# A change to a kernel

A Trainium2 kernel in Tile for eight cores. Each change is traced through the code before it is run; then its result is given, and at the end why.

## The inputs

From the reference program:

~~~python
D_MODEL = 1024
BATCH = 1
SEQ = 512
DEPTH = 1
CHUNK = 64
D_SC = D_MODEL
SC_WIDTH = 3
D_CF = D_MODEL
CF_WIDTH = 31
D_POOL = D_MODEL
POOL_WINDOWS = (2, 4, 8, 16)
N_POOL_GROUPS = len(POOL_WINDOWS)
POOL_GROUP = D_POOL // N_POOL_GROUPS
N_BRANCHES = 3
SPLITS = np.cumsum([D_SC, D_SC, D_SC, D_CF, D_CF, D_POOL]).tolist()
IN_COLS = 3 * D_SC + 2 * D_CF + D_POOL + N_BRANCHES * D_MODEL
N_EXPERTS = 32
TOP_K = 4
D_FF = D_MODEL
SWIGLU_LIMIT = 7.0
SWIGLU_ALPHA = 1.702
EXPERT_BLOCK = 128
NORM_EPS = 1e-6
LN_EPS = 1e-5
N_MOD = 6
kernel_name = "hybrid_conv_pool_moe_streaming_block"
_drawn_inputs = setup_float32
def setup_float32(seed: int = 0) -> dict:
    key = jax.random.key(0)
    ks = jax.random.split(key, 32)
    f32 = jnp.float32
    d = D_MODEL
    def nrm(k, shape, scale):
        return jax.random.normal(k, shape, f32) * scale
    def gain(k, shape):
        return 1.0 + 0.05 * jax.random.normal(k, shape, f32)
    return {
        "x": nrm(ks[0], (BATCH, SEQ, d), 1.0),
        "c": nrm(ks[1], (BATCH, d), 1.0),
        "ada_w": nrm(ks[2], (DEPTH, d, N_MOD * d), 0.5 * d ** -0.5),
        "ada_b": nrm(ks[3], (DEPTH, N_MOD * d), 0.01),
        "mix_pre_g": gain(ks[4], (DEPTH, d)),
        "mix_post_g": gain(ks[5], (DEPTH, d)),
        "w_in": nrm(ks[6], (DEPTH, d, IN_COLS), d ** -0.5),
        "sc_conv": nrm(ks[7], (DEPTH, SC_WIDTH, D_SC), SC_WIDTH ** -0.5),
        "sc_out": nrm(ks[8], (DEPTH, D_SC, d), D_SC ** -0.5),
        "cf_conv": nrm(ks[9], (DEPTH, CF_WIDTH, D_CF), CF_WIDTH ** -0.5),
        "cf_conv_b": nrm(ks[10], (DEPTH, D_CF), 0.01),
        "cf_ln_g": gain(ks[11], (DEPTH, D_CF)),
        "cf_ln_b": nrm(ks[12], (DEPTH, D_CF), 0.01),
        "cf_out": nrm(ks[13], (DEPTH, D_CF, d), D_CF ** -0.5),
        "cf_out_b": nrm(ks[14], (DEPTH, d), 0.01),
        "pool_w": nrm(ks[15], (DEPTH, N_POOL_GROUPS, POOL_GROUP, POOL_GROUP), POOL_GROUP ** -0.5),
        "pool_scale": gain(ks[16], (DEPTH, d)),
        "w_o": nrm(ks[17], (DEPTH, d, d), d ** -0.5),
        "moe_pre_g": gain(ks[18], (DEPTH, d)),
        "moe_post_g": gain(ks[19], (DEPTH, d)),
        "w_router": nrm(ks[20], (DEPTH, d, N_EXPERTS), d ** -0.5),
        "b_router": nrm(ks[21], (DEPTH, N_EXPERTS), 0.01),
        "w_gu": nrm(ks[22], (DEPTH, N_EXPERTS, d, 2 * D_FF), d ** -0.5),
        "b_gu": nrm(ks[23], (DEPTH, N_EXPERTS, 2 * D_FF), 0.01),
        "w_down": nrm(ks[24], (DEPTH, N_EXPERTS, D_FF, d), D_FF ** -0.5),
        "b_down": nrm(ks[25], (DEPTH, N_EXPERTS, d), 0.01),
    }
def setup_float32(seed=0):
    import zlib
    import numpy as np
    out = dict(_drawn_inputs(seed))
    spreads = {}
    factors = {'cf_conv_b': 6.347,
     'cf_ln_g': 4.029,
     'cf_ln_b': 8.0,
     'cf_out_b': 8.0,
     'pool_scale': 2.89,
     'moe_post_g': 3.995,
     'b_router': 3.721,
     'b_gu': 8.0,
     'b_down': 8.0}
    for name, (base, spread) in spreads.items():
        noise = np.random.default_rng([zlib.crc32(name.encode()), seed]).standard_normal(out[name].shape)
        drawn = base * np.exp(spread * noise) if base else spread * noise
        out[name] = __import__('jax').numpy.asarray(drawn.astype(out[name].dtype))
    for name, factor in factors.items():
        out[name] = (out[name] * factor).astype(out[name].dtype)
    return out
def setup_inputs():
    return {k: jnp.asarray(v).astype(jnp.bfloat16) for k, v in setup_float32(0).items()}
~~~

## The kernel

This version passes the check below. Parts that the changes do not touch are left out, as marked.

~~~python
import numpy as np
import concourse.bass as bass
import concourse.tile as tile
from concourse import mybir
AX = ("core_a", "core_b", "hbm")
BF = mybir.dt.bfloat16
F16 = mybir.dt.float16
F32 = mybir.dt.float32
I32 = mybir.dt.int32
ALU = mybir.AluOpType
AF = mybir.ActivationFunctionType
# ... lines 12 to 19 stand in the diff
        "ada_w": (None, AX, None),
        "sc_conv": (None, None, AX),
        "cf_conv": (None, None, AX),
        "cf_conv_b": (None, AX),
        "w_gu": (None, AX, None, None),
        "b_gu": (None, AX, None),
# ... lines 26 to 46 left out
def kernel(tc, ins, outs):
    nc = tc.nc
    G, SP = nc.gpsimd, nc.sync
    V, S, PE = (_InOrder(tc, e) for e in (nc.vector, nc.scalar, nc.tensor))
    out = outs[0]
    ctab = nc.inline_tensor(_core_table(), name="ctab")
    from contextlib import ExitStack
    with ExitStack() as es:
        cp = es.enter_context(tc.sbuf_pool(name="const", bufs=1))
        wp = es.enter_context(tc.sbuf_pool(name="wts", bufs=1))
        pp = es.enter_context(tc.psum_pool(name="ps", bufs=1))
        def mmps(name, dt=F32, shape=(128, 512)):
            return pp.tile(list(shape), dt, name=name, tag="mm", bufs=5)
        def smps(name, dt=F32, shape=(128, 512)):
            return pp.tile(list(shape), dt, name=name, tag="sm", bufs=2)
        K = 1024
        GU0, GU1, GU2, DN0, DN1, PH = 0, 32 * K, 64 * K, 96 * K, 112 * K, 128 * K
# ... lines 64 to 72 left out
        def warm(n):
            if not warm_ps:
                warm_ps.append(pp.tile([128, 512], F32, name="warm_ps", tag="warm", bufs=1))
                wsrc = cst("wsrc", [128, 512], BF)
                V.memset(wsrc[:], 0.0)
                warm_ps.append(wsrc)
            for _ in range(n):
                PE.matmul(warm_ps[0][:], lhsT=warm_ps[1][:, 0:128], rhs=warm_ps[1][:], start=True, stop=True)
        def rt(reg, name, shape, dt=F32):
            sz = int(np.prod(shape[1:])) * (2 if dt in (BF, F16) else 4)
            return wp.tile(list(shape), dt, name=name, offset=at(reg, sz))
        def cst(name, shape, dt=F32):
            return cp.tile(shape, dt, name=name)
        def tmp(name, shape=(128, 512), dt=F32, bufs=3):
            return cp.tile(list(shape), dt, name=name, tag="tmp%s%d" % (dt, int(np.prod(shape[1:]))), bufs=bufs)
        warm(10)
        pid_sp = SP.partition_id()
        pid_v = V.partition_id()
        prev = []
        def paced(dst, src, cost=1, limit=1.3e6):
            n = 2 * cost * int(np.prod(dst.shape))
            i = SP.dma_start(out=dst, in_=src)
            tot = n
            for j, (p, m) in enumerate(reversed(prev)):
                if tot + m > limit:
                    tc.add_manual_dep(i.ins, p.ins.name, mybir.DependencyInfo(mybir.DependencyClass.Sync, mybir.DependencyReason.DATA), reason="pace")
                    break
                tot += m
            prev.append((i, n))
        acc = rt("PH", "acc", [128, 4, 1024], F16)
        G.memset(acc[:], 0.0)
        hall = rt("PH", "hall", [128, 4, 1024], F16)
        x_sb = rt("GU0", "x_sb", [128, 4, 1024], BF)
        xn = rt("GU0", "xn", [128, 4, 1024], F16)
        dg = rt("GU0", "dg", [128, 34, 128], BF)
        ada = rt("DN0", "ada", [128, 2048], BF)
        ada2 = rt("DN0", "ada2", [128, 4096], BF)
        junk = rt("DN0", "junk", [128, 1024], F16)
        w_in = rt("GU1", "w_in", [128, 8, 9, 128], BF)
        hT = rt("GU1", "hT", [128, 8, 512], F16)
        eps6 = cst("eps6", [128, 1])
        V.memset(eps6[:], 1e-6)
        eps5 = cst("eps5", [128, 1])
        V.memset(eps5[:], 1e-5)
        dum = cst("dum", [128, 1])
        def preload(func, src):
# ... lines 119 to 138 stand in the diff
            for k in (0, 4):
                paced(w_in[:, k:k + 4, s, :], wv[:, k:k + 4, s, bass.ds(pid_sp, 1), :], cost=2)
# ... lines 141 to 154 stand in the diff
        pw = rt("PH", "pw", [128, 4, 2, 256], BF)
        cfo = wp.tile([128, 8, 1024], BF, name="cfo", offset=GU2)
        wo = wp.tile([128, 8, 1024], BF, name="wo", offset=GU2 + 16 * K)
        def wload(t, nm):
            for k in range(8):
                paced(t[:, k, :], ins[nm][0, k * 128:(k + 1) * 128, :])
        cob = rt("DN0", "cob", [1, 1024], BF)
        paced(cob[:], ins["cf_out_b"][:, :])
# ... lines 163 to 172 stand in the diff
            src = ins["w_gu"][0, e].rearrange("(k p) n -> p k n", p=128)
            for q in range(4):
                for c in (q * 256, 1024 + q * 256):
                    for k in (0, 4):
                        paced(t[:, k:k + 4, c:c + 256], src[:, k:k + 4, c:c + 256], limit=limit)
        def load_dn(e, limit=1.3e6):
            t = dn_t[e] = dn_t[e - 2] if e > 1 else wp.tile([128, 8, 1024], BF, name=f"dn{e}", offset=dn_off[e])
            for k in range(8):
                paced(t[:, k, :], ins["w_down"][0, e, k * 128:(k + 1) * 128, :], limit=limit)
        preload(AF.Sigmoid, eps6[:])
        identb = cst("identb", [128, 128], BF)
        onesm = cst("onesm", [128, 128], BF)
        ones1 = cst("ones1", [128, 128], BF)
        modr1 = cst("modr1", [128, 8, 16])
        modr2 = cst("modr2", [128, 8, 32])
        rc_sa = rt("PH", "rc_sa", [128, 8, 64], F16)
        rc_p = rt("PH", "rc_p", [128, 8, 64], F16)
        rc_v = rt("PH", "rc_v", [128, 8, 64], F16)
        rcg = rt("PH", "rcg", [128, 8, 3, 64], F16)
# ... lines 192 to 197 stand in the diff
            cc = cm.__enter__()
            ccs["cm"], ccs["cc"] = cm, cc
            ccs["sem"] = {id(o): r for o, r in zip(outs_, cc.sems)}
        def close_cc():
            ccs["cm"].__exit__(None, None, None)
        def exch(dst, src, mode, pattern, sizes=None):
# ... lines 204 to 210 stand in the diff
        sgc = cst("sgc", [128, 1])
        S.activation(out=sgc[:], in_=c_sb[:], func=AF.Sigmoid)
        preload(AF.Sqrt, sgc[:])
        ca = cst("ca", [128, 1], F16)
        V.tensor_tensor(out=ca[:], in0=c_sb[:], in1=sgc[:], op=ALU.mult)
        V.tensor_copy(out=identb[:], in_=identh)
        ssq = cst("ssq", [128, 4])
        srt = cst("srt", [128, 4])
        rst = cst("rst", [128, 4])
        def sq_act(b):
# ... lines 221 to 234 stand in the diff
        for j in range(16):
# ... lines 236 to 257 stand in the diff
        V.tensor_tensor(out=mod[:, 0:16], in0=mod[:, 0:16], in1=ada_b[:, 0:16], op=ALU.add)
        V.scalar_tensor_tensor(out=a1[:], in0=mod[:, 8:16], scalar=1.0, in1=vtA[:, 35:43], op0=ALU.add, op1=ALU.mult)
        for k in range(8):
            ps = mmps("ps_t", F16, (128, 512))
            for b in range(4):
                PE.transpose(ps[:, b * 128:(b + 1) * 128], xn[:, b, k * 128:(k + 1) * 128], identh)
            if k % 2 == 0:
                V.tensor_scalar(out=hT[:, k, :], in0=ps[:], scalar1=a1[:, k:k + 1], scalar2=mod[:, k:k + 1], op0=ALU.mult, op1=ALU.add)
            else:
                S.activation(out=hT[:, k, :], in_=ps[:], func=AF.Identity, scale=a1[:, k:k + 1], bias=mod[:, k:k + 1])
        def section(s):
            ps = mmps(f"ps_s{s}")
# ... lines 270 to 272 left out
        vpad = rt("GU1", "vpad", [128, 542], F16)
        V.memset(vpad[:, 0:30], 0.0)
        cxp = rt("GU1", "cxp", [128, 514], F16)
        V.memset(cxp[:, 0:2], 0.0)
        up_ = rt("GU0", "up_", [128, 528])
        V.memset(up_[:, 0:16], 0.0)
        s2 = rt("GU0", "s2", [128, 528])
        V.memset(s2[:, 0:16], 0.0)
        s4 = rt("GU0", "s4", [128, 528])
        V.memset(s4[:, 0:16], 0.0)
        ps_a = section(3)
        ps_g = section(4)
        sg = tmp("sg")
# ... lines 286 to 303 stand in the diff
        p_s = rt("GU1", "p_s", [128, 512], F16)
# ... lines 305 to 313 stand in the diff
        S.copy(out=c_s[:], in_=ps_c[:])
        ps_x = section(2)
        V.tensor_tensor(out=cxp[:, 2:514], in0=ps_x[:], in1=c_s[:], op=ALU.mult)
        ps_b = section(0)
        b_s = tmp("b_s")
        sqv = cp.tile([128, 8, 64], F16, name="sqv", tag="rsq", bufs=1)
        S.activation(out=sqv[:], in_=rc_v[:], func=AF.Square)
        S.copy(out=b_s[:], in_=ps_b[:])
        ps_st = smps("ps_st", shape=(128, 128))
        for k in range(8):
            PE.matmul(ps_st[:, 0:64], lhsT=onesm[:], rhs=rc_v[:, k, :], start=(k == 0), stop=(k == 7))
# ... lines 325 to 327 left out
        V.tensor_copy(out=mu[:], in_=ps_st[:])
        mu2 = cst("mu2", [128, 64])
        V.tensor_tensor(out=mu2[:], in0=mu[:, 0:64], in1=mu[:, 0:64], op=ALU.mult)
        var = cst("var", [128, 64])
        V.tensor_tensor(out=var[:], in0=mu[:, 64:128], in1=mu2[:], op=ALU.subtract)
        sln = cst("sln", [128, 64])
        S.activation(out=sln[:], in_=var[:], func=AF.Sqrt, bias=eps5[:])
# ... lines 335 to 339 left out
        V.tensor_tensor(out=z1[:].rearrange("p (k t) -> p k t", k=8), in0=rc_v[:], in1=mu[:, 0:64].unsqueeze(1).to_broadcast([128, 8, 64]), op=ALU.subtract)
        sa = rt("GU1", "sa", [128, 512], F16)
        V.tensor_tensor(out=sa[:], in0=ps_c3[:], in1=b_s[:], op=ALU.mult)
        exch(rc_sa, sa[:], "rearrange", "R p (S t) -> S p R t")
        ps = smps("ps_mod2", shape=(128, 32))
        for j in range(16, 48):
            PE.matmul(ps[:, j - 16:j - 15], lhsT=ada2[:, (j - 16) * 128:(j - 15) * 128], rhs=ca[:], start=True, stop=True)
        S.copy(out=modp2[:], in_=ps[:])
        exch(modr2, modp2[:], "repeat", "R p f -> S p R f")
        rln = cst("rln", [128, 64])
        V.reciprocal(out=rln[:], in_=sln[:])
        vtB = cst("vtB", [128, 120])
        ps = smps("ps_vB", BF, (128, 128))
        PE.transpose(ps[:, 0:120], vB[:], identb[0:120, 0:120])
        V.tensor_copy(out=vtB[:], in_=ps[:, 0:120])
# ... lines 355 to 358 left out
        def bc(v8, t=64):
            return v8.unsqueeze(2).to_broadcast([128, 8, t])
        def bt(v, t=64):
            return v.unsqueeze(1).to_broadcast([128, 8, t])
        def r3(t):
            return t[:].rearrange("p (k t) -> p k t", k=8)
        gt_s = [rt("PH", f"gt{i}", [128, 512], F16) for i in range(3)]
        def gate(i):
            ps = section(6 + i)
# ... lines 368 to 370 left out
        V.tensor_tensor(out=r3(z2), in0=r3(z1), in1=bt(rln[:]), op=ALU.mult)
        z4 = rt("PH", "z4", [128, 512])
        sz = tmp("sz")
        vn = rt("PH", "vn", [128, 8, 64], F16)
# ... lines 375 to 378 left out
        V.tensor_tensor(out=vn[:].rearrange("p k t -> p (k t)"), in0=z4[:], in1=sz[:], op=ALU.mult)
        gate(1)
        gate(2)
        def proj(w, rhs, name, brow=None):
            ps = mmps(name)
# ... lines 384 to 394 left out
        yc = tmp("yc")
        V.tensor_tensor(out=r3(yc), in0=r3(ps_yc), in1=bc(vec("pool_scale")), op=ALU.mult)
        xT = cst("xT", [128, 512])
        ps = smps("ps_xT", BF, (128, 512))
        for k in range(8):
            PE.transpose(ps[:, k * 64:(k + 1) * 64], xo[:, k * 128:(k + 1) * 128], identb[0:64, 0:64])
        S.copy(out=xT[:], in_=ps[:])
        V.tensor_reduce(out=mod[:, 16:48], in_=modr2[:].rearrange("p r f -> p f r"), axis=XY.X, op=ALU.add)
        V.tensor_tensor(out=mod[:, 16:48], in0=mod[:, 16:48], in1=ada_b[:, 16:48], op=ALU.add)
        gA = cst("gA", [128, 8])
        V.tensor_tensor(out=gA[:], in0=mod[:, 16:24], in1=vec("mix_post_g"), op=ALU.mult)
# ... lines 406 to 423 stand in the diff
        V.tensor_tensor(out=r3(base), in0=r3(yc), in1=rc_g[2], op=ALU.mult)
# ... lines 425 to 443 stand in the diff
            S.activation(out=s_[:], in_=p_[:], func=AF.Sqrt, bias=eps6[:])
# ... lines 445 to 459 stand in the diff
        h2T = cst("h2T", [128, 8, 64], F16)
        S.copy(out=h2T[:].rearrange("p k t -> p (k t)"), in_=t6[:])
# ... lines 462 to 493 stand in the diff
        load_gu(0)
        load_dn(0)
        load_gu(1)
        load_dn(1, 1e9)
        load_gu(2, 1e9)
        utb = cst("utb", [128, 128], BF)
        V.tensor_copy(out=utb[:], in_=uth)
# ... lines 501 to 515 stand in the diff
        ps_p = smps("ps_p", shape=(128, 16))
        for b in range(4):
            for b2 in range(b):
                PE.matmul(ps_p[:, b * 4:b * 4 + 4], lhsT=ones1[:], rhs=mk[:, b2 * 4:b2 * 4 + 4], start=(b2 == 0), stop=False)
            PE.matmul(ps_p[:, b * 4:b * 4 + 4], lhsT=utb[:], rhs=mk[:, b * 4:b * 4 + 4], start=(b == 0), stop=True)
        cnt = cst("cnt", [1, 5], I32)
        over = cst("over", [1, 3, 4])
        V.tensor_tensor(out=over[:], in0=ps_c[:].unsqueeze(1).to_broadcast([1, 3, 4]), in1=thr[:], op=ALU.is_gt)
        hs = cst("hs", [1, 1])
        ov2 = cst("ov2", [1, 3, 4])
        V.scalar_tensor_tensor(out=ov2[:], in0=over[:], scalar=1.0, in1=pw3[:], op0=ALU.mult, op1=ALU.mult, accum_out=hs[:])
        V.tensor_scalar(out=cnt[:, 4:5], in0=hs[:], scalar1=81.0, scalar2=None, op0=ALU.min)
        big = cst("big", [128, 16])
        V.tensor_scalar(out=big[:], in0=mk, scalar1=-10000.0, scalar2=10000.0, op0=ALU.mult, op1=ALU.add)
        posm = cst("posm", [128, 4, 4])
        V.tensor_tensor(out=posm[:].rearrange("p b e -> p (b e)"), in0=ps_p[:], in1=big[:], op=ALU.add)
        V.tensor_copy(out=cnt[:, 0:4], in_=ps_c[:])
        gl = cst("gl", [128, 4, 4], F16)
        V.tensor_copy(out=gl[:], in_=gall[:, :, bass.ds(pid_v * 4, 4)])
        close_cc()
        caps["PH"][0] = PH + 16384
        MT = {"XT": (3072, 1), "actT": (3072, 1), "gq": (1024, 2), "uq": (1024, 2), "sq": (1024, 1), "ohT": (1024, 6), "yb": (2048, 4)}
        offs = {n: at("PH", sz * nb) for n, (sz, nb) in MT.items()}
        def mt(name):
            sz, nb = MT[name]
            return wp.tile([128, sz // 2], F16, name=name, tag=name, bufs=nb, offset=offs[name])
        def onehot(e, W, pm):
            oh = tmp("oh")[:].bitcast(F16)[:, 0:4 * W].rearrange("p (b w) -> p b w", b=4)
            for b in range(4):
                V.tensor_scalar(out=oh[:, b, :], in0=iotah[:, 0:W], scalar1=pm[:, b, e:e + 1], scalar2=None, op0=ALU.is_equal)
            return oh
# ... lines 547 to 553 stand in the diff
                for kk in range(kg):
                    k = g * kg + kk
                    for b in range(4):
                        PE.matmul(ps[:, kk * W:(kk + 1) * W], lhsT=hall[:, b, k * 128:(k + 1) * 128], rhs=oh[:, b, 0:W], start=(b == 0), stop=(b == 3))
                dst = XT[:, g * kg:(g + 1) * kg, :]
                pv = ps[:, 0:kg * W].rearrange("p (k w) -> p k w", w=W)
                if g % 2 == 0:
                    V.tensor_copy(out=dst, in_=pv)
                else:
                    S.copy(out=dst, in_=pv)
            gs, ohT = [], []
            for s0, n in blocks(W):
                ps_g = smps("ps_gs", shape=(128, 1))
# ... lines 567 to 578 left out
        def gate_up(e, W, XT, mid=None):
            gu = gu_t[e]
            aT = mt("actT")[:, 0:8 * W].rearrange("p (f w) -> p f w", f=8)
            jg = min(4, 512 // W)
            for q in range(8 // jg):
                gq, uq, sq = (mt(n)[:, 0:jg * W].rearrange("p (j w) -> p j w", j=jg) for n in ("gq", "uq", "sq"))
                for half, dstt in ((0, gq), (1, uq)):
                    ps = mmps("ps_gu")
# ... lines 587 to 601 left out
        def down(e, W, aT, gs):
            ybs = []
            for i, (s0, n) in enumerate(blocks(W)):
                yb = mt("yb")
                pss = [mmps("ps_dn") for h in range(2)]
                for f0 in (0, 4):
                    for h in range(2):
                        for f in range(f0, f0 + 4):
                            PE.matmul(pss[h][0:n, :], lhsT=aT[:, f, s0:s0 + n], rhs=dn_t[e][:, f, h * 512:(h + 1) * 512], start=(f == 0), stop=(f == 7))
                for h in range(2):
                    S.activation(out=yb[0:n, h * 512:(h + 1) * 512], in_=pss[h][0:n, :], func=AF.Copy, scale=gs[i][0:n, :])
                ybs.append((n, yb))
            return ybs
        def scatter(pairs, first=False, split=True):
            bl = [(n, o, y) for ohT, ybs in pairs for o, (n, y) in zip(ohT, ybs)]
            for bp in range(2):
                for h in range(2):
                    for b in (2 * bp, 2 * bp + 1):
                        ps = mmps("ps_sc")
# ... lines 621 to 630 stand in the diff
                            V.tensor_copy(out=dst, in_=ps[:])
                        else:
                            V.tensor_tensor(out=dst, in0=ps[:], in1=dst, op=ALU.add)
        def late_loads(e):
            if e == 0:
                load_dn(2, 1e9)
                load_gu(3, 1e9)
            if e == 1:
                load_dn(3, 1e9)
# ... lines 640 to 646 stand in the diff
                    oh = onehot(e + 1, ws[e + 1], posm)
# ... lines 648 to 655 stand in the diff
        def general():
            V.memset(acc[:], 0.0)
            pl = cp.tile([128, 4, 4], F32, name="posl", tag="posl", bufs=1)
            for e in range(4):
                n = nc.values_load(cnt[0:1, e:e + 1], min_val=0, max_val=512)
                V.tensor_copy(out=pl[:], in_=posm[:])
                with tc.For_i(0, (n + 127) // 128):
                    XT, gs, ohT = dispatch(e, 128, onehot(e, 128, pl))
                    scatter([(ohT, down(e, 128, gate_up(e, 128, XT), gs))])
                    V.tensor_scalar(out=pl[:], in0=pl[:], scalar1=-128.0, scalar2=None, op0=ALU.add)
                late_loads(e)
        which = nc.values_load(cnt[0:1, 4:5], min_val=0, max_val=81)
        oh0 = onehot(0, WL, posm)
# ... lines 669 to 720 stand in the diff
~~~

## The check

Each version is built for the chip and then run in the instruction-level simulator with its race detector on. The run must end, and the outputs must be finite and agree with the reference within bounds. A version can fail by a data race, a semaphore race, a deadlock, NaN or inf, wrong values, a read of memory that it has not written, or a refusal by the build. The simulator fills memory that was never written with NaN and refuses most reads of bytes that still belong to an earlier tile. Tile gives a tile its slot at its first write; tiles of one tag take their slots in the order in which the code first writes them, while other ready work may be reordered; a deadlock over slots is found when the kernel is built.

## Change 1, to the kernel above

~~~diff
--- before.py
+++ after.py
@@ -12,8 +12,8 @@
 XY = mybir.AxisListType
 GROUPS = [list(range(8))]
 C = 128
-LEV = (64, 128, 192)
-WL = LEV[-1]
+WL = 192
+LEV = ((80, 128, WL), (64, 128, WL), (80, 128, WL), (64, 128, WL))
 def input_shard_spec():
     return {
         "c": (None, AX),
@@ -119,20 +119,20 @@
             S.activation(out=dum[0:src.shape[0], :], in_=src, func=func, scale=0.0, bias=eps6[0:src.shape[0], :])
         c_sb = cst("c_sb", [128, 1], BF)
         S.dma_start(out=c_sb[:], in_=ins["c"][:, :].rearrange("a p -> p a"))
+        paced(ada[:], ins["ada_w"][0, :, 0:2048], limit=9e6)
         kt = nc.inline_tensor(np.concatenate([np.eye(128), np.triu(np.ones((128, 128)), 1), np.broadcast_to(np.arange(WL), (128, WL))], 1).astype(np.float16), name="kt")
         ktab = cst("ktab", [128, 256 + WL], F16)
         S.dma_start(out=ktab[:], in_=kt[:, :])
         identh, uth, iotah = ktab[:, 0:128], ktab[:, 128:256], ktab[:, 256:256 + WL]
         xv = ins["x"][0].rearrange("(b p) d -> p b d", p=128)
-        paced(x_sb[:, 0:2, :], xv[:, 0:2, :], limit=9e6)
-        paced(ada[:], ins["ada_w"][0, :, 0:2048], limit=9e6)
-        paced(x_sb[:, 2:4, :], xv[:, 2:4, :], limit=9e6)
+        for h in range(2):
+            paced(x_sb[:, 2 * h:2 * h + 2, :], xv[:, 2 * h:2 * h + 2, :], limit=9e6)
         vA = cst("vA", [91, 128], BF)
-        S.dma_start(out=vA[0:31, :], in_=ins["cf_conv"][0])
-        S.dma_start(out=vA[31:34, :], in_=ins["sc_conv"][0])
-        S.dma_start(out=vA[34:35, :], in_=ins["cf_conv_b"][:, :])
-        S.dma_start(out=vA[35:43, :], in_=ins["mix_pre_g"][0, :].rearrange("(r c) -> r c", c=128))
-        S.dma_start(out=vA[43:91, :], in_=ins["ada_b"][0, :].rearrange("(r c) -> r c", c=128))
+        SP.dma_start(out=vA[34:35, :], in_=ins["cf_conv_b"][:, :])
+        SP.dma_start(out=vA[35:43, :], in_=ins["mix_pre_g"][0, :].rearrange("(r c) -> r c", c=128))
+        SP.dma_start(out=vA[43:91, :], in_=ins["ada_b"][0, :].rearrange("(r c) -> r c", c=128))
+        SP.dma_start(out=vA[0:31, :], in_=ins["cf_conv"][0])
+        SP.dma_start(out=vA[31:34, :], in_=ins["sc_conv"][0])
         wv = ins["w_in"][0].rearrange("(k p) (s r c) -> p k s r c", p=128, s=9, r=8)
         wg = ins["w_in"][0].rearrange("(k p) n -> p k n", p=128)[:, :, 6144:9216].rearrange("p k (r c) -> p k r c", r=8)
         def wsec(s):
@@ -141,14 +141,14 @@
         for s in (3, 4, 5, 1, 2, 0):
             wsec(s)
         tab = rt("PH", "tab", [128, 20])
-        S.dma_start(out=tab[:], in_=ctab[bass.ds(S.partition_id(), 1), :].to_broadcast([128, 20]))
+        paced(tab[:], ctab[bass.ds(pid_sp, 1), :].to_broadcast([128, 20]))
         for k in (0, 4):
             paced(w_in[:, k:k + 4, 6:9, :].rearrange("p k s c -> p k (s c)"), wg[:, k:k + 4, bass.ds(pid_sp, 1), :])
         for h in range(2):
             paced(ada2[:, h * 2048:(h + 1) * 2048], ins["ada_w"][0, :, 2048 + h * 2048:4096 + h * 2048])
         xo = rt("PH", "xo", [64, 1024], BF)
         paced(xo[:], ins["x"][0, bass.ds(pid_sp * 64, 64), :])
-        wr = cst("wr", [128, 8, 32], BF)
+        wr = rt("PH", "wr", [128, 8, 32], BF)
         br = cst("br", [1, 32], BF)
         bd = cst("bd", [32, 1024], BF)
         sco = wp.tile([128, 8, 1024], BF, name="sco", offset=DN1)
@@ -163,10 +163,10 @@
         wload(sco, "sc_out")
         paced(pw[:], ins["pool_w"][0].rearrange("g (k p) n -> p g k n", p=128))
         wload(cfo, "cf_out")
-        wload(wo, "w_o")
         paced(wr[:], ins["w_router"][0].rearrange("(k p) e -> p k e", p=128))
         paced(br[:], ins["b_router"][:, :])
         paced(bd[:], ins["b_down"][0])
+        wload(wo, "w_o")
         gu_t, dn_t = {}, {}
         def load_gu(e, limit=1.3e6):
             t = gu_t[e] = gu_t[0] if e == 3 else wp.tile([128, 8, 2048], BF, name=f"gu{e}", offset=gu_off[e])
@@ -192,6 +192,7 @@
         rcg_s = [rcg[:, :, j, :] for j in range(3)]
         rc_g = [rcg[:].rearrange("p r j t -> p (r j) t")[:, 8 * n:8 * n + 8, :] for n in range(3)]
         gall = cst("gall", [128, 4, 32], F16)
+        mall = cst("mall", [128, 4, 32], BF)
         ccs = {}
         def open_cc(outs_, name):
             cm = tc.collective(replica_groups=GROUPS, shared_outs=[o[:] for o in outs_], sems=len(outs_), stream=name)
@@ -204,7 +205,7 @@
             cc, recv = ccs["cc"], ccs["sem"][id(dst)]
             inc = cc.remote_dma_broadcast_einops(dst[:], src, remote_sem=recv, sizes=sizes, **{mode: pattern})
             cc.wait_inc(recv, inc, acquire=[dst[:]])
-        open_cc([modr1, modr2, rc_v, rc_sa, rc_p, *rcg_s, hall, gall], "mix")
+        open_cc([modr1, modr2, rc_v, rc_sa, rc_p, *rcg_s, hall, gall, mall], "mix")
         onesh = cst("onesh", [128, 64], F16)
         for t, n in ((onesm, 1.0 / 1024.0), (ones1, 1.0), (onesh, 1.0)):
             V.memset(t[:], n)
@@ -221,14 +222,6 @@
             S.activation(out=junk[:], in_=x_sb[:, b, :], func=AF.Square, scale=1.0 / 32.0, accum_out=ssq[:, b:b + 1])
         def sq_dve(b):
             V.scalar_tensor_tensor(out=xn[:, b, :], in0=x_sb[:, b, :], scalar=1.0 / 1024.0, in1=x_sb[:, b, :], op0=ALU.mult, op1=ALU.mult, accum_out=ssq[:, b:b + 1])
-        sq_act(0)
-        sq_dve(1)
-        warm(6)
-        vtA = cst("vtA", [128, 91])
-        psv = smps("ps_vA", BF, (128, 128))
-        PE.transpose(psv[:, 0:91], vA[:], identb[0:91, 0:91])
-        V.tensor_copy(out=vtA[:], in_=psv[:, 0:91])
-        ada_b = vtA[:, 43:91]
         modp1 = cst("modp1", [128, 16])
         modp2 = cst("modp2", [128, 32])
         ps = smps("ps_mod1", shape=(128, 16))
@@ -236,22 +229,32 @@
             PE.matmul(ps[:, j:j + 1], lhsT=ada[:, j * 128:(j + 1) * 128], rhs=ca[:], start=True, stop=True)
         V.tensor_copy(out=modp1[:], in_=ps[:])
         exch(modr1, modp1[:], "repeat", "R p f -> S p R f")
+        sq_act(0)
+        sq_dve(1)
+        S.activation(out=srt[:, 0:2], in_=ssq[:, 0:2], func=AF.Sqrt, bias=eps6[:])
+        V.reciprocal(out=rst[:, 0:2], in_=srt[:, 0:2])
+        warm(6)
         sq_act(2)
         sq_dve(3)
-        S.activation(out=srt[:], in_=ssq[:], func=AF.Sqrt, bias=eps6[:])
-        V.reciprocal(out=rst[:], in_=srt[:])
-        warm(8)
+        S.activation(out=srt[:, 2:4], in_=ssq[:, 2:4], func=AF.Sqrt, bias=eps6[:])
+        for b in range(2):
+            V.tensor_scalar(out=xn[:, b, :], in0=x_sb[:, b, :], scalar1=rst[:, b:b + 1], scalar2=None, op0=ALU.mult)
+        V.reciprocal(out=rst[:, 2:4], in_=srt[:, 2:4])
+        vtA = cst("vtA", [128, 91])
+        psv = smps("ps_vA", BF, (128, 128))
+        PE.transpose(psv[:, 0:91], vA[:], identb[0:91, 0:91])
+        ada_b = vtA[:, 43:91]
+        warm(6)
         vB = cst("vB", [120, 128], BF)
         VB = ("mix_post_g", "moe_pre_g", "moe_post_g", "cf_ln_g", "cf_ln_b", "cf_out_b", "pool_scale")
         for i, nm in enumerate(VB):
             G.dma_start(out=vB[i * 8:i * 8 + 8, :], in_=ins[nm][0, :].rearrange("(r c) -> r c", c=128))
         G.dma_start(out=vB[56:120, :], in_=ins["b_gu"][0].rearrange("e (r c) -> (e r) c", c=128))
-        for b in range(4):
-            if b < 3:
-                V.tensor_scalar(out=xn[:, b, :], in0=x_sb[:, b, :], scalar1=rst[:, b:b + 1], scalar2=None, op0=ALU.mult)
-            else:
-                S.activation(out=xn[:, b, :], in_=x_sb[:, b, :], func=AF.Copy, scale=rst[:, b:b + 1])
-        preload(AF.Sigmoid, srt[:, 0:1])
+        V.tensor_scalar(out=xn[:, 2, :], in0=x_sb[:, 2, :], scalar1=rst[:, 2:3], scalar2=None, op0=ALU.mult)
+        S.activation(out=xn[:, 3, 0:512], in_=x_sb[:, 3, 0:512], func=AF.Copy, scale=rst[:, 3:4])
+        V.tensor_scalar(out=xn[:, 3, 512:1024], in0=x_sb[:, 3, 512:1024], scalar1=rst[:, 3:4], scalar2=None, op0=ALU.mult)
+        V.tensor_copy(out=vtA[:], in_=psv[:, 0:91])
+        preload(AF.Sigmoid, srt[:, 2:3])
         mod = cst("mod", [128, 48])
         a1 = cst("a1", [128, 8])
         V.tensor_reduce(out=mod[:, 0:16], in_=modr1[:].rearrange("p r f -> p f r"), axis=XY.X, op=ALU.add)
@@ -286,18 +289,25 @@
         S.activation(out=sg[:], in_=ps_g[:], func=AF.Sigmoid)
         def diag(j):
             V.tensor_scalar(out=dg[:, j, :], in0=identb[:], scalar1=vtA[:, j:j + 1], scalar2=None, op0=ALU.mult)
-        for j in range(27):
+        for j in range(26):
             diag(j)
         V.tensor_tensor(out=vpad[:, 30:542], in0=ps_a[:], in1=sg[:], op=ALU.mult)
-        for j in range(27, 34):
-            diag(j)
         ps_u = section(5)
         S.copy(out=up_[:, 16:528], in_=ps_u[:])
         ps_cv = mmps("ps_cv")
-        for j in range(31):
-            PE.matmul(ps_cv[:], lhsT=dg[:, j, :], rhs=vpad[:, j:j + 512], start=(j == 0), stop=(j == 30))
+        for j in range(26):
+            PE.matmul(ps_cv[:], lhsT=dg[:, j, :], rhs=vpad[:, j:j + 512], start=(j == 0), stop=(j == 25))
+        taps = [tmp("tap") for i in range(2)]
+        V.tensor_scalar(out=taps[0][:], in0=vpad[:, 26:538], scalar1=vtA[:, 26:27], scalar2=vtA[:, 34:35], op0=ALU.mult, op1=ALU.add)
+        for j in range(27, 31):
+            V.scalar_tensor_tensor(out=taps[j % 2 == 1][:], in0=vpad[:, j:j + 512], scalar=vtA[:, j:j + 1], in1=taps[j % 2 == 0][:], op0=ALU.mult, op1=ALU.add)
         V.tensor_tensor(out=s2[:, 16:528], in0=up_[:, 16:528], in1=up_[:, 15:527], op=ALU.add)
+        for j in range(31, 34):
+            diag(j)
         V.scalar_tensor_tensor(out=s4[:, 16:528], in0=s2[:, 14:526], scalar=tab[:, 16:17], in1=s2[:, 16:528], op0=ALU.mult, op1=ALU.add)
+        vc = rt("GU1", "vc", [128, 512], F16)
+        V.tensor_tensor(out=vc[:], in0=ps_cv[:], in1=taps[0][:], op=ALU.add)
+        exch(rc_v, vc[:], "rearrange", "R p (S t) -> S p R t")
         V.scalar_tensor_tensor(out=s2[:, 16:528], in0=s4[:, 12:524], scalar=tab[:, 17:18], in1=s4[:, 16:528], op0=ALU.mult, op1=ALU.add)
         V.scalar_tensor_tensor(out=s4[:, 16:528], in0=s2[:, 8:520], scalar=tab[:, 18:19], in1=s2[:, 16:528], op0=ALU.mult, op1=ALU.add)
         V.tensor_tensor(out=s2[:, 16:32], in0=s4[:, 16:32], in1=tab[:, 0:16], op=ALU.mult)
@@ -305,9 +315,6 @@
         V.scalar_tensor_tensor(out=p_s[:, 16:512], in0=s4[:, 32:528], scalar=tab[:, 19:20], in1=up_[:, 32:528], op0=ALU.mult, op1=ALU.subtract)
         V.tensor_tensor(out=p_s[:, 0:16], in0=s2[:, 16:32], in1=up_[:, 16:32], op=ALU.subtract)
         exch(rc_p, p_s[:], "rearrange", "R p (S t) -> S p R t")
-        vc = rt("GU1", "vc", [128, 512], F16)
-        S.activation(out=vc[:], in_=ps_cv[:], func=AF.Identity, bias=vtA[:, 34:35])
-        exch(rc_v, vc[:], "rearrange", "R p (S t) -> S p R t")
         preload(AF.Sqrt, vc[:, 0:1])
         ps_c = section(1)
         c_s = tmp("c_s")
@@ -406,18 +413,15 @@
         a2 = cst("a2", [128, 8])
         V.scalar_tensor_tensor(out=a2[:], in0=mod[:, 32:40], scalar=1.0, in1=vec("moe_pre_g"), op0=ALU.add, op1=ALU.mult)
         sh2 = mod[:, 24:32]
-        onesf = cst("onesf", [1, 64])
-        V.memset(onesf[:], 1.0)
+        ones64 = cst("ones64", [128, 64])
+        V.memset(ones64[:], 1.0)
+        onesf = ones64[0:1, :]
         wrf = cst("wrf", [128, 8, 32])
-        V.tensor_copy(out=wrf[:], in_=wr[:])
         dsh = tmp("dsh")[:].bitcast(F16).rearrange("p (k c) -> p k c", k=8)
         for k in range(8):
             V.tensor_scalar(out=dsh[:, k, :], in0=identh, scalar1=sh2[:, k:k + 1], scalar2=None, op0=ALU.mult)
-        ps_br = smps("ps_br", shape=(1, 32))
-        for k in range(8):
-            PE.matmul(ps_br[:], lhsT=sh2[:, k:k + 1], rhs=wrf[:, k, :], start=(k == 0), stop=(k == 7))
-        brf = cst("brf", [1, 32])
-        V.tensor_tensor(out=brf[:], in0=ps_br[:], in1=br[:], op=ALU.add)
+        identf = cst("identf", [128, 128])
+        V.tensor_copy(out=identf[:], in_=identh)
         gB = cst("gB", [128, 8])
         V.tensor_tensor(out=gB[:], in0=mod[:, 40:48], in1=vec("moe_post_g"), op=ALU.mult)
         base = rt("PH", "base", [128, 512])
@@ -425,19 +429,34 @@
         t2 = tmp("t2")
         V.tensor_tensor(out=r3(t2), in0=r3(ps_ya), in1=rc_g[0], op=ALU.mult)
         V.tensor_tensor(out=base[:], in0=base[:], in1=t2[:], op=ALU.add)
+        dgb = [z4, rt("PH", "dgb", [128, 512])]
+        for k in range(8):
+            V.tensor_scalar(out=dgb[k // 4][:, (k % 4) * 128:(k % 4) * 128 + 128], in0=identf[:], scalar1=gB[:, k:k + 1], scalar2=None, op0=ALU.mult)
         ps_yb = proj(cfo, vn, "ps_yb", cob)
+        gBr = cst("gBr", [64, 1024])
+        ps_g = [mmps("ps_gB", shape=(64, 512)) for h in range(2)]
+        for h in range(2):
+            PE.matmul(ps_g[h][:], lhsT=ones64[:], rhs=dgb[h][:], start=True, stop=True)
+            S.copy(out=gBr[:, h * 512:(h + 1) * 512], in_=ps_g[h][:])
+        V.tensor_copy(out=wrf[:], in_=wr[:])
         t3 = tmp("t3")
         V.tensor_tensor(out=r3(t3), in0=r3(ps_yb), in1=rc_g[1], op=ALU.mult)
+        ps_br = smps("ps_br", shape=(1, 32))
+        for k in range(8):
+            PE.matmul(ps_br[:], lhsT=sh2[:, k:k + 1], rhs=wrf[:, k, :], start=(k == 0), stop=(k == 7))
+        brf = cst("brf", [1, 32])
         mT = rt("PH", "mT", [128, 8, 64], F16)
         V.tensor_tensor(out=mT[:].rearrange("p k t -> p (k t)"), in0=t3[:], in1=base[:], op=ALU.add)
-        warm(4)
+        V.tensor_tensor(out=brf[:], in0=ps_br[:], in1=br[:], op=ALU.add)
         ps_y = proj(wo, mT, "ps_y")
-        def rms_sq(src, name, t=64, between=None):
+        warm(2)
+        def rms_sq(src, name, t, between, nwarm):
             sq = cp.tile([128, 8, t], F16, name=name + "_sq", tag="rsq%d" % t, bufs=2 if t < 64 else 1)
             S.activation(out=sq[:].rearrange("p k t -> p (k t)"), in_=src, func=AF.Square)
             p_ = smps(name + "_ps", shape=(128, t))
             for k in range(8):
                 PE.matmul(p_[:], lhsT=onesm[:], rhs=sq[:, k, :], start=(k == 0), stop=(k == 7))
+            warm(nwarm)
             if between is not None:
                 between()
             s_ = cst(name + "_s", [128, t])
@@ -445,15 +464,16 @@
             r_ = cst(name + "_r", [128, t])
             V.reciprocal(out=r_[:], in_=s_[:])
             return r_
-        preload(AF.Sqrt, sz[:, 0:1])
+        preload(AF.Sqrt, vn[:, 0, 0:1])
         yg = tmp("yg")
-        ry = rms_sq(ps_y[:], "ry", 64, lambda: V.tensor_tensor(out=r3(yg), in0=r3(ps_y), in1=bc(gA[:]), op=ALU.mult))
+        ry = rms_sq(ps_y[:], "ry", 64, lambda: V.tensor_tensor(out=r3(yg), in0=r3(ps_y), in1=bc(gA[:]), op=ALU.mult), 9)
         t5 = tmp("t5")
         V.tensor_tensor(out=r3(t5), in0=r3(yg), in1=bt(ry[:]), op=ALU.mult)
         x1T = cst("x1T", [128, 512])
         V.tensor_tensor(out=x1T[:], in0=t5[:], in1=xT[:], op=ALU.add)
         xa = tmp("xa")
-        rx1 = rms_sq(x1T[:], "rx1", 64, lambda: V.tensor_tensor(out=r3(xa), in0=r3(x1T), in1=bc(a2[:]), op=ALU.mult))
+        rx1 = rms_sq(x1T[:], "rx1", 64, lambda: V.tensor_tensor(out=r3(xa), in0=r3(x1T), in1=bc(a2[:]), op=ALU.mult), 6)
+        x1r = cst("x1r", [64, 1024])
         t6 = tmp("t6")
         V.tensor_tensor(out=r3(t6), in0=r3(xa), in1=bt(rx1[:]), op=ALU.mult)
         preload(AF.Exp, rx1[:, 0:1])
@@ -462,32 +482,40 @@
         ps_l = smps("ps_l", shape=(64, 32))
         for k in range(8):
             PE.matmul(ps_l[:], lhsT=r3(t6)[:, k, :], rhs=wrf[:, k, :], start=(k == 0), stop=False)
-        PE.matmul(ps_l[:], lhsT=onesf[:], rhs=brf[:], start=False, stop=True)
+        PE.matmul(ps_l[:], lhsT=onesf, rhs=brf[:], start=False, stop=True)
         ps_h = [mmps("ps_h", shape=(64, 512)) for h in range(2)]
         for k in range(8):
             o_ = ps_h[k // 4][:, (k % 4) * 128:(k % 4) * 128 + 128]
             PE.matmul(o_, lhsT=h2T[:, k, :], rhs=identh, start=True, stop=False)
             PE.matmul(o_, lhsT=onesh[:], rhs=dsh[:, k, :], start=False, stop=True)
         top8 = cst("top8", [64, 8])
+        ps_x1 = [mmps("ps_x1", shape=(64, 512)) for h in range(2)]
+        for k in range(8):
+            PE.matmul(ps_x1[k // 4][:, (k % 4) * 128:(k % 4) * 128 + 128], lhsT=r3(x1T)[:, k, :], rhs=identf[:], start=True, stop=True)
+        h2r = cp.tile([64, 1024], F16, name="h2r", tag="rows", bufs=1)
+        for h in range(2):
+            S.copy(out=h2r[:, h * 512:(h + 1) * 512], in_=ps_h[h][:])
         V.max(out=top8[:], in_=ps_l[:])
+        mks = cst("mks", [64, 32], BF)
+        V.tensor_scalar(out=mks[:], in0=ps_l[:], scalar1=top8[:, 3:4], scalar2=None, op0=ALU.is_ge)
+        exch(mall, mks[:], "repeat", "R (b t) e -> S (R t) b e", sizes={"b": 4, "t": 16})
+        exch(hall, h2r[:], "repeat", "R (b t) d -> S (R t) b d", sizes={"b": 4, "t": 16})
         lg = cst("lg", [64, 32])
         V.tensor_scalar(out=lg[:], in0=ps_l[:], scalar1=top8[:, 0:1], scalar2=None, op0=ALU.subtract)
         ex = cst("ex", [64, 32])
         S.activation(out=ex[:], in_=lg[:], func=AF.Exp)
+        for h in range(2):
+            S.copy(out=x1r[:, h * 512:(h + 1) * 512], in_=ps_x1[h][:])
         em = cst("em", [64, 32])
         es_ = cst("es_", [64, 1])
-        V.scalar_tensor_tensor(out=em[:], in0=ps_l[:], scalar=top8[:, 3:4], in1=ex[:], op0=ALU.is_ge, op1=ALU.mult, accum_out=es_[:])
+        V.scalar_tensor_tensor(out=em[:], in0=mks[:], scalar=1.0, in1=ex[:], op0=ALU.mult, op1=ALU.mult, accum_out=es_[:])
         ri = cst("ri", [64, 1])
         V.reciprocal(out=ri[:], in_=es_[:])
         gts = cst("gts", [64, 32], F16)
         V.tensor_scalar(out=gts[:], in0=em[:], scalar1=ri[:], scalar2=None, op0=ALU.mult)
         exch(gall, gts[:], "repeat", "R (b t) e -> S (R t) b e", sizes={"b": 4, "t": 16})
-        h2r = cp.tile([64, 1024], F16, name="h2r", tag="rows", bufs=1)
-        S.copy(out=h2r[:, 0:512], in_=ps_h[0][:])
-        V.tensor_copy(out=h2r[:, 512:1024], in_=ps_h[1][:])
         S.activation(out=dum[0:64, :], in_=ex[:, 0:1], func=AF.Sigmoid)
-        exch(hall, h2r[:], "repeat", "R (b t) d -> S (R t) b d", sizes={"b": 4, "t": 16})
-        ps_gT = smps("ps_gT", F16, (32, 64))
+        ps_gT = mmps("ps_gT", F16, (32, 64))
         PE.transpose(ps_gT[:], gts[:], ktab[0:64, 0:64])
         gT = cst("gT", [32, 64], F16)
         S.copy(out=gT[:], in_=ps_gT[:])
@@ -501,15 +529,18 @@
         pw3 = cst("pw3", [1, 3, 4])
         thr = cst("thr", [1, 3, 4])
         for i in range(3):
-            V.memset(thr[:, i, :], float(LEV[i]))
+            for e in range(4):
+                V.memset(thr[:, i, e:e + 1], float(LEV[e][i]))
         for i in range(4):
             V.memset(pw3[:, 0:2, i], float(3 ** i))
         V.memset(pw3[:, 2, :], 81.0)
-        tmask = cst("tmask", [128, 16], F16)
-        V.tensor_reduce(out=tmask[:], in_=identh.rearrange("p (r t) -> p t r", t=16), axis=XY.X, op=ALU.max)
-        mk = cst("mk", [128, 4, 4], BF)
-        V.tensor_scalar(out=mk[:], in0=gall[:, :, bass.ds(pid_v * 4, 4)], scalar1=0.0, scalar2=None, op0=ALU.is_gt)
-        mk = mk[:].rearrange("p b e -> p (b e)")
+        tmask = cst("tmask", [128, 4, 64], F16)
+        V.memset(tmask[:], 0.0)
+        for b in range(4):
+            V.tensor_reduce(out=tmask[:, b, b * 16:b * 16 + 16], in_=identh.rearrange("p (r t) -> p t r", t=16), axis=XY.X, op=ALU.max)
+        mk4 = cst("mk", [128, 4, 4], BF)
+        V.tensor_copy(out=mk4[:], in_=mall[:, :, bass.ds(pid_v * 4, 4)])
+        mk = mk4[:].rearrange("p b e -> p (b e)")
         ps_c = smps("ps_cn", shape=(1, 4))
         for b in range(4):
             PE.matmul(ps_c[:], lhsT=ones1[:, 0:1], rhs=mk[:, b * 4:b * 4 + 4], start=(b == 0), stop=(b == 3))
@@ -547,7 +578,7 @@
         def blocks(W):
             return [(s, min(128, W - s)) for s in range(0, W, 128)]
         def dispatch(e, W, oh):
-            kg = min(8, 512 // W)
+            kg = min(4, 512 // W)
             XT = mt("XT")[:, 0:8 * W].rearrange("p (k w) -> p k w", k=8)
             for g in range(8 // kg):
                 ps = mmps("ps_d")
@@ -621,10 +652,12 @@
                         dst = acc[:, b, h * 512:(h + 1) * 512]
                         act = split and b % 2 == 1
                         add = act and not first
-                        for i, (n, o, y) in enumerate(bl):
-                            PE.matmul(ps[:], lhsT=o[0:n, b * 128:(b + 1) * 128], rhs=y[0:n, h * 512:(h + 1) * 512], start=(i == 0), stop=(i == len(bl) - 1 and not add))
+                        mms = [(o[0:n, b * 128:(b + 1) * 128], y[0:n, h * 512:(h + 1) * 512]) for n, o, y in bl]
                         if add:
-                            PE.matmul(ps[:], lhsT=identh, rhs=dst, start=False, stop=True)
+                            mms.append((identh, dst))
+                        mms.sort(key=lambda m: m[0].shape[0] <= 64, reverse=b % 2 == 1)
+                        for i, (l, r) in enumerate(mms):
+                            PE.matmul(ps[:], lhsT=l, rhs=r, start=(i == 0), stop=(i == len(mms) - 1))
                         if act:
                             S.copy(out=dst, in_=ps[:])
                         elif first:
@@ -640,7 +673,7 @@
         def variant(ws):
             nxt = dispatch(0, ws[0], oh0)
             res = {}
-            mids = {2: lambda: scatter([res[0], res[1]], first=True), 3: lambda: scatter([res[2]], split=False)}
+            mids = {2: lambda: scatter([res[0], res[1]], first=True), 3: lambda: scatter([res[2]])}
             for e in range(4):
                 XT, gs, ohT = nxt
                 if e < 3:
@@ -648,8 +681,6 @@
                 aT = gate_up(e, ws[e], XT, mids.get(e))
                 if e < 3:
                     nxt = dispatch(e + 1, ws[e + 1], oh)
-                else:
-                    preload(AF.Sqrt, aT[:, 7, 0:1])
                 res[e] = ohT, down(e, ws[e], aT, gs)
                 late_loads(e)
             scatter([res[3]])
@@ -669,52 +700,39 @@
         for arm in tc.Switch(which, 82):
             prev.clear()
             if arm < 81:
-                variant([LEV[arm // 3 ** e % 3] for e in range(4)])
+                variant([LEV[e][arm // 3 ** e % 3] for e in range(4)])
             else:
                 general()
         prev.clear()
-        yr = [gu_t[1][:, 2 * i:2 * i + 2, :].bitcast(F16).rearrange("p a (b d) -> p (a b) d", d=1024)[:, 0:2, :] for i in range(2)]
-        oall = [gu_t[i + 1][0:32, 4:8, :].rearrange("p a (b d) -> p (a b) d", d=1024) for i in range(2)]
+        yr = [gu_t[1][:, b, 0:1024].bitcast(F16) for b in range(4)]
+        oall = [gu_t[2][0:64, 2 * h:2 * h + 2, :].rearrange("p a (b d) -> p (a b) d", d=512) for h in range(2)]
+        orow = [gu_t[2][0:64, 6, h * 512:(h + 1) * 512] for h in range(2)]
+        preload(AF.Sqrt, acc[:, 3, 0:1])
         open_cc(yr + oall, "out")
-        for i in range(2):
-            exch(yr[i], acc[:, 2 * i:2 * i + 2, :], "rearrange", "R (S t) b d -> S (R t) b d")
-        HF = range(2)
-        ps_f = [mmps("ps_f", shape=(128, 256)) for i in HF]
-        sqf = [cst(f"sqf{i}", [128, 8, 32], F16) for i in HF]
-        srf = [cst(f"srf{i}", [128, 32]) for i in HF]
-        rf = [cst(f"rf{i}", [128, 32]) for i in HF]
-        yg2 = [tmp("yg2", (128, 256)) for i in HF]
-        t7 = [tmp("t7", (128, 256)) for i in HF]
-        ob = [cst(f"ob{i}", [128, 8, 32], BF) for i in HF]
-        orow = [gu_t[2][0:32, i, 0:1024] for i in HF]
-        ps_n = [smps("ps_n", shape=(128, 32)) for i in HF]
-        def f1(i):
-            for k in range(8):
-                PE.matmul(ps_f[i][:, k * 32:(k + 1) * 32], lhsT=bd[:, k * 128:(k + 1) * 128], rhs=gT[:, i * 32:(i + 1) * 32], start=True, stop=False)
-                for b in range(2):
-                    PE.matmul(ps_f[i][:, k * 32 + b * 16:k * 32 + b * 16 + 16], lhsT=yr[i][:, b, k * 128:(k + 1) * 128], rhs=tmask[:], start=False, stop=(b == 1))
-            S.activation(out=sqf[i][:].rearrange("p k t -> p (k t)"), in_=ps_f[i][:], func=AF.Square)
-            V.tensor_tensor(out=r3(yg2[i]), in0=r3(ps_f[i]), in1=bc(gB[:], 32), op=ALU.mult)
-            for k in range(8):
-                PE.matmul(ps_n[i][:], lhsT=onesm[:], rhs=sqf[i][:, k, :], start=(k == 0), stop=(k == 7))
-            S.activation(out=srf[i][:], in_=ps_n[i][:], func=AF.Sqrt, bias=eps6[:])
-        def f2(i):
-            V.reciprocal(out=rf[i][:], in_=srf[i][:])
-            V.tensor_tensor(out=r3(t7[i]), in0=r3(yg2[i]), in1=bt(rf[i][:], 32), op=ALU.mult)
-            V.tensor_tensor(out=ob[i][:], in0=r3(t7[i]), in1=r3(x1T)[:, :, i * 32:(i + 1) * 32], op=ALU.add)
-        def f3(i):
-            ps_ob = mmps("ps_ob", BF, (32, 1024))
-            for k in range(8):
-                PE.transpose(ps_ob[:, k * 128:(k + 1) * 128], ob[i][:, k, :], identb[:])
-            S.copy(out=orow[i], in_=ps_ob[:])
-            exch(oall[i], orow[i], "repeat", "R p d -> S p R d")
-        f1(0)
-        f2(0)
-        f1(1)
-        f3(0)
-        f2(1)
-        f3(1)
+        for b in range(4):
+            exch(yr[b], acc[:, b, :], "rearrange", "R (S t) d -> S (R t) d")
+        H = [slice(h * 512, (h + 1) * 512) for h in range(2)]
+        ps_f = [mmps("ps_f", shape=(64, 512)) for h in range(2)]
+        for h in range(2):
+            PE.matmul(ps_f[h][:], lhsT=gT[:], rhs=bd[:, H[h]], start=True, stop=False)
+        for b in range(4):
+            for h in range(2):
+                PE.matmul(ps_f[h][:], lhsT=tmask[:, b, :], rhs=yr[b][:, H[h]], start=False, stop=(b == 3))
+        ss = cst("ss", [64, 4])
+        yg2 = [tmp("yg2", (64, 512)) for h in range(2)]
+        sqf = cp.tile([64, 512], F16, name="sqf", tag="rows", bufs=1)
+        for h in range(2):
+            S.activation(out=sqf[:], in_=ps_f[h][:], func=AF.Square, scale=1.0 / 32.0, accum_out=ss[:, h:h + 1])
+            V.tensor_tensor(out=yg2[h][:], in0=ps_f[h][:], in1=gBr[:, H[h]], op=ALU.mult)
+            if h == 0:
+                V.tensor_scalar(out=ss[:, 2:3], in0=ss[:, 0:1], scalar1=1e-6, scalar2=None, op0=ALU.add)
+        S.activation(out=ss[:, 3:4], in_=ss[:, 1:2], func=AF.Sqrt, bias=ss[:, 2:3])
+        rf = cst("rf", [64, 1])
+        V.reciprocal(out=rf[:], in_=ss[:, 3:4])
+        for h in range(2):
+            V.scalar_tensor_tensor(out=orow[h], in0=yg2[h][:], scalar=rf[:], in1=x1r[:, H[h]], op0=ALU.mult, op1=ALU.add)
+            exch(oall[h], orow[h], "repeat", "R p d -> S p R d")
         close_cc()
-        ov = out[0].rearrange("(r h p) d -> h p r d", h=2, p=32)
+        ov = out[0].rearrange("(r p) (h d) -> h p r d", p=64, h=2)
         for i in range(2):
             SP.dma_start(out=ov[i], in_=oall[i][:])
~~~

### Trace

**1. Hunks in diff order.**
- `LEV` becomes four triples, with `WL = 192`.
- The `ada` load goes first; the `vA` loads and `tab` move to SP. `wr` moves to region PH, and the `wo` load follows `bd`.
- New `mall` [128,4,32] BF joins the "mix" outs (11 to 12 semaphores).
- The `ps_mod1` matmuls and their `exch` move up. The rms of `x` is split into column pairs, and `vtA` is copied late.
- Convolution: 26 taps stay on PE and 5 move to V through two `tap` tiles. `vc` is sent before `p_s`.
- `ones64`, `identf`, `dgb`, `gBr`; `wrf`, `ps_br` and `brf` move; `rms_sq` gains warm counts.
- `ps_x1`/`x1r`, `mks`, the early `hall` send, `ps_gT` in tag mm.
- `thr`, `tmask` [128,4,64], `mk4`, `kg`, the scatter sort, `mids[3]`.
- The tail is rewritten token-major: four `yr`, two `oall`, `orow`, `sqf` in tag `rows`.

**2. Early order.** `ps_mod1` and `ps_vA` use the two sm slots. `ps_mod1` is freed by `V.tensor_copy(out=modp1...)`, which precedes the `vtA` copy on V. The first consumers of `vtA` and `ada_b` are `mod[:, 0:16]` and `a1`, both after the moved copy. Rst columns: S writes `srt[:, 0:2]`, V inverts it and scales blocks 0 and 1; then `srt[:, 2:4]`, `rst[:, 2:4]`, and blocks 2 and 3. Block 3 is split into 0:512 on S and 512:1024 on V, so all columns are written. `sq_dve(3)` used `xn[:, 3]` as scratch, but both final writers need `rst[:, 3:4]`, which depends on it. Is there a V/S cycle? V waits for S at `srt`, and S waits for V at `ssq` columns issued earlier on V. No cycle forms.

**3. Taps.** j=26 writes `taps[0]` with the bias `vtA[:, 34:35]`. j=27: `27 % 2 == 1` selects output 1, and `27 % 2 == 0` selects input 0. j=28 goes 1 to 0, j=29 goes 0 to 1, and j=30 ends in `taps[0]`, which `vc` adds. The PE loop stops at j=25, matching `stop=(j == 25)`. The slices reach column 542, the width of `vpad`. Diagonals 26 to 30 of `dg` stay unwritten; the printed reads are 0 to 25 and diag 31 to 33 is still made, while the consumer of 31 to 33 is not printed. The tag has 3 slots: `sg`, tap, tap. `c_s` takes the slot of `sg`, whose last read is the `vpad` product, and `b_s` follows the release of a tap. No slot cycle.

**4. `wr` in PH, and `dgb`.** `wr` is 512 bytes, written by `paced` and read by the `wrf` copy, which precedes `ps_br` and `ps_l`. `z4` is reused after its last printed reader, the `vn` product; a V write to the same tile is ordered after its readers. The diagonal halves hold `gB`, so `ones64.T @ dgb` gives gB over 512 columns on 64 rows, with fp32 for both operands. `onesf` is row 0 of `ones64`, [1,64].

**5. PSUM slots.** At `gBr`: `ps_yb` plus two make 3 of 5. Around routing: two `ps_h`, two `ps_x1` and `ps_gT` make 5; `ps_y` was released by `yg` earlier. The S copies that free `ps_h` wait only on PE. `ps_x1` packs four closed products in one bank with `start=True` each; the Trainium skill's PSUM page says that this clears bits, not data, so completed columns survive. The sm tag holds at most two tiles: `ps_br` is freed by `brf` before the `ry_ps` and `rx1_ps` chain needs it.

**6. Routing.** `mks` compares `ps_l` with its own fourth maximum, giving exact 0 or 1 in BF. `em` multiplies it by `ex`, equal to the old fused form. `mall` is received with the same pattern as `gall`, and V reads it under `exch`'s wait. All cores issue mall, hall, gall in one order. Could an fp16 gate underflow differ between mask and gate? It would then contribute zero, harmless.

**7. Levels.** `thr[:, i, e]` is `LEV[e][i]`; `pw3` gives 3^e for levels 0 and 1, and 81 past 192. `LEV[e][arm // 3 ** e % 3]` decodes the same digits. For W=80: `kg`=4, 320 columns; `jg`=4; one block of n=80. W=192: `kg`=2, 384 columns, and XT takes 3072 bytes, exactly its size. `oh` needs 4×192=768 of 1024 fp16. Lines 567 to 578 and 587 to 601 are left out.

**8. Scatter.** The sort moves K≤64 operands last or first; `start` and `stop` follow the sorted index, so exactly one start opens the bank. The identity operand carries `dst`, read before S overwrites it. `mids[3]` now uses this path on odd blocks, after `first=True` filled `acc`.

**9. Tail.** `yr[b]` is row b of `gu_t[1]`, [128,1024] fp16. `tmask[:, b, b*16+t]` is 1 where p%16 = t, so `ps_f` row b*16+t sums the eight cores, the same token order as `R (b t) d`. `oall[h]` is rows 2h and 2h+1, 4096 elements = 8×512; `orow` is row 6, disjoint. The view `ov[i]` is [64,8,512]. Scale 1/32 squared gives 1/1024; `ss[:, 2:3]` adds 1e-6 once before the Sqrt. `sqf` waits for `h2r`'s release in the single `rows` slot; that reader was sent before `close_cc`. S and V both read a `ps_f` bank: Tile serializes two engines on one bank.

**10. Space.** PH printed before the experts: 16384+96+2048+512+4096+3072+3072+3072+2048+1024+2048+2048+1024 = 40544 bytes, below the later 16384+25600 = 41984. Const additions: mall 256, identf 512, gBr 4096, x1r 4096, mks 64, tmask 480, ss 16 = 9520. Removed: wr 512, sqf 1024, srf 256, rf 256, ob 1024, and the 256-wide tmp tag 3072 = 6144. Net about +3.4 KB. The printed const tiles come to roughly 39 KB against about 212,800−173056, about 39,700, if PH ends at its expert peak. Omitted const tiles and the cap prevent an exact total; this stays an open risk.

**11. Weighing.** No order, slot or value fault follows from the printed lines. The riskiest new access is `orow` beside received `oall` in `gu_t[2]`, closed by row 6 against rows 0 to 3. A build refusal for space is the main residual. The forecast is that the version passes.

Verdict before the run: it passes the check (chance of passing: 77 in 100).

### Result

The version passed the check.

## Why change 1 passed

A near version deadlocked:

~~~text
concourse.bass_interp.DeadlockException: Deadlock detected!
Tile gu2_1099 (needed by I-1100, InstDMACopy from kernel.py::94) is waiting for a slot of tag 'offset=65536 bytes=32768 bufs=1 align_bytes=32' of pool 'wts' (bufs=1); live tiles on the bytes of that tag's free slots: wo_175.
Tile dgb_852 (needed by I-853, InstTensorScalarPtr from kernel.py::43) is waiting for a slot of tag 'tmpdt.float32512' of pool 'const' (bufs=3); all of that tag's slots are held by dsh_745, sz_585, t3_847.
If the tiles on a line above must be live at the same time, raise bufs= for their tag or give some of them another tag.
[cut]
~~~

From that version to this one (the hunks that bear on the fault; 12 others are left out):

~~~diff
--- before.py
+++ after.py
@@ -436,19 +430,26 @@
         V.tensor_tensor(out=r3(t2), in0=r3(ps_ya), in1=rc_g[0], op=ALU.mult)
         V.tensor_tensor(out=base[:], in0=base[:], in1=t2[:], op=ALU.add)
+        dgb = [z4, rt("PH", "dgb", [128, 512])]
+        for k in range(8):
+            V.tensor_scalar(out=dgb[k // 4][:, (k % 4) * 128:(k % 4) * 128 + 128], in0=identf[:], scalar1=gB[:, k:k + 1], scalar2=None, op0=ALU.mult)
         ps_yb = proj(cfo, vn, "ps_yb", cob)
-        t3 = tmp("t3")
-        V.tensor_tensor(out=r3(t3), in0=r3(ps_yb), in1=rc_g[1], op=ALU.mult)
         gBr = cst("gBr", [64, 1024])
         ps_g = [mmps("ps_gB", shape=(64, 512)) for h in range(2)]
         for h in range(2):
-            dgb = tmp("dgb")
-            for k in range(4):
-                V.tensor_scalar(out=dgb[:, k * 128:(k + 1) * 128], in0=identf[:], scalar1=gB[:, 4 * h + k:4 * h + k + 1], scalar2=None, op0=ALU.mult)
-            PE.matmul(ps_g[h][:], lhsT=ones64[:], rhs=dgb[:], start=True, stop=True)
+            PE.matmul(ps_g[h][:], lhsT=ones64[:], rhs=dgb[h][:], start=True, stop=True)
             S.copy(out=gBr[:, h * 512:(h + 1) * 512], in_=ps_g[h][:])
+        V.tensor_copy(out=wrf[:], in_=wr[:])
+        t3 = tmp("t3")
+        V.tensor_tensor(out=r3(t3), in0=r3(ps_yb), in1=rc_g[1], op=ALU.mult)
+        ps_br = smps("ps_br", shape=(1, 32))
+        for k in range(8):
+            PE.matmul(ps_br[:], lhsT=sh2[:, k:k + 1], rhs=wrf[:, k, :], start=(k == 0), stop=(k == 7))
+        brf = cst("brf", [1, 32])
         mT = rt("PH", "mT", [128, 8, 64], F16)
         V.tensor_tensor(out=mT[:].rearrange("p k t -> p (k t)"), in0=t3[:], in1=base[:], op=ALU.add)
+        V.tensor_tensor(out=brf[:], in0=ps_br[:], in1=br[:], op=ALU.add)
         ps_y = proj(wo, mT, "ps_y")
-        def rms_sq(src, name, t=64, between=None):
+        warm(2)
+        def rms_sq(src, name, t, between, nwarm):
             sq = cp.tile([128, 8, t], F16, name=name + "_sq", tag="rsq%d" % t, bufs=2 if t < 64 else 1)
             S.activation(out=sq[:].rearrange("p k t -> p (k t)"), in_=src, func=AF.Square)
@@ -463,7 +465,7 @@
             V.reciprocal(out=r_[:], in_=s_[:])
             return r_
-        preload(AF.Sqrt, sz[:, 0:1])
+        preload(AF.Sqrt, vn[:, 0, 0:1])
         yg = tmp("yg")
-        ry = rms_sq(ps_y[:], "ry", 64, lambda: V.tensor_tensor(out=r3(yg), in0=r3(ps_y), in1=bc(gA[:]), op=ALU.mult))
+        ry = rms_sq(ps_y[:], "ry", 64, lambda: V.tensor_tensor(out=r3(yg), in0=r3(ps_y), in1=bc(gA[:]), op=ALU.mult), 9)
         t5 = tmp("t5")
         V.tensor_tensor(out=r3(t5), in0=r3(yg), in1=bt(ry[:]), op=ALU.mult)
~~~

The place most easily broken is the three-slot tag `tmpdt.float32512`. In the near version `dgb = tmp("dgb")` came after `t3`, and the message names the holders: `dsh`, `sz`, `t3`. Each was released only past `dgb`, so none could free:
- `t3` is last read by `mT`, later than the `dgb` write on in-order V.
- `sz` was last read by `preload(AF.Sqrt, sz[:, 0:1])`, behind S's `gBr` copies, which need `dgb`.
- `dsh` is read by the `ps_h` matmuls, further down that chain.

The line about `gu2` and `wo` is likely a consequence: `wo` frees after `ps_y`, which needs `mT`.

Here `dgb = [z4, rt("PH", "dgb", [128, 512])]` draws nothing from that tag, and it is written before `t3` exists. `z4` was last read by the `vn` product, earlier on V. `preload(AF.Sqrt, vn[:, 0, 0:1])` lets `sz` go at that product. Past `t3`, `dsh` is the only long holder, so `yg`, `t5`, `xa` and `t6` rotate through the other slots, each freed by an earlier V instruction or by PE/S work that does not wait on the newcomer. Which of the two edits alone would suffice was not run. The message gives the wait and the three holders; that a slot comes free only after all of a holder's accesses is how Tile releases a tile, and which access is last is read from the code.

On a chip. No chip run of this version is shown, and a pass in the simulator leaves that open.

The trace in hindsight. The forecast was right. Step 4 comes nearest: it sees `z4` reused "after its last printed reader, the `vn` product". It does not ask why `dgb` avoids `tmp`, and step 3 counts that tag only around the taps, so step 11's "No order, slot or value fault" lacked the `dsh`/`sz`/`t3` count. False: step 1, "11 to 12 semaphores"; the old list has ten outs (`modr1`, `modr2`, `rc_v`, `rc_sa`, `rc_p`, three of `rcg_s`, `hall`, `gall`), so it goes from 10 to 11. The pass settles step 10's open space total and the unprinted consumers of diagonals 31 to 33 in step 3. Step 7 left lines 567 to 578 and 587 to 601 unread.

To carry over. When a change adds a scratch tile to a shared tag, list that tag's live holders at its first write and, if they fill the tag's slots, check that at least one holder's last access comes before, not behind, that write on the in-order engines.
